# A change to a kernel

A Trainium2 kernel in Tile. Each change is traced through the code before it is run; then its result is given, and at the end why.

## The inputs

From the reference program:

~~~python
D_MODEL = 1024
BATCH = 1
SEQ = 256
DEPTH = 2
CONV_DIM = 512
CONV_WIDTH = 3
RET_HEADS = 4
RET_HEAD_DIM = 128
RET_DIM = RET_HEADS * RET_HEAD_DIM
GLA_HEADS = 4
GLA_KEY_HEAD_DIM = 64
GLA_VAL_HEAD_DIM = 128
GLA_KEY_DIM = GLA_HEADS * GLA_KEY_HEAD_DIM
GLA_VAL_DIM = GLA_HEADS * GLA_VAL_HEAD_DIM
GLA_GATE_RANK = 16
GLA_GATE_TAU = 16.0
N_BRANCHES = 3
CHUNK = 64
D_FF = (((8 * D_MODEL + 2) // 3 + 255) // 256) * 256
ROPE_BASE = 10000.0
EPS = 1e-6
IN_COLS = 3 * CONV_DIM + 4 * RET_DIM + 2 * GLA_KEY_DIM + 2 * GLA_VAL_DIM + GLA_GATE_RANK + N_BRANCHES * D_MODEL
GRID_W = 64
CTX_LEN = 256
CONV_K = 31
MLSTM_HEADS = 4
MLSTM_DIM = 1024
MLSTM_HEAD_DIM = MLSTM_DIM // MLSTM_HEADS
MLSTM_CHUNK = 64
M_INIT = -1e30
ATTN_HEADS = 8
ATTN_KV_HEADS = 2
ATTN_GROUP = ATTN_HEADS // ATTN_KV_HEADS
ATTN_HEAD_DIM = 64
ATTN_DIM = ATTN_HEADS * ATTN_HEAD_DIM
KV_DIM = ATTN_KV_HEADS * ATTN_HEAD_DIM
Q_BLOCK = 128
ROPE_THETA = 10000.0
D_FF_2 = 2816
FFN_CONV_K = 3
N_BRANCH = 3
def setup_inputs(seed=0):
    out = dict(first_inputs(seed))
    for name, value in second_inputs(seed + 1).items():
        if name != "x":
            out[name + "_2"] = value
    return out
def setup_inputs(seed=0):
    import zlib
    import numpy as np
    out = dict(_drawn_inputs(seed))
    spreads = {}
    factors = {'ada_b_2': 4.141,
     'norm1_w_2': 8.0,
     'norm2_w_2': 8.0,
     'branch_gate_b_2': 8.0,
     'conv_dw_b_2': 8.0,
     'conv_ln_w_2': 8.0,
     'conv_ln_b_2': 8.0,
     'mlstm_norm_w_2': 8.0,
     'q_norm_w_2': 8.0,
     'k_norm_w_2': 8.0,
     'ffn_conv_b_2': 8.0}
    for name, (base, spread) in spreads.items():
        noise = np.random.default_rng([zlib.crc32(name.encode()), seed]).standard_normal(out[name].shape)
        drawn = base * np.exp(spread * noise) if base else spread * noise
        out[name] = jnp.asarray(drawn.astype(out[name].dtype))
    for name, factor in factors.items():
        out[name] = (out[name] * factor).astype(out[name].dtype)
    return out
~~~

## The kernel

This version passes the check below. Parts that the changes do not touch are left out, as marked.

~~~python
import math
from contextlib import ExitStack
import numpy as np
import concourse.bass as bass
from concourse import mybir
F32 = mybir.dt.float32
F32R = mybir.dt.float32r
I32 = mybir.dt.int32
U8 = mybir.dt.uint8
AF = mybir.ActivationFunctionType
ALU = mybir.AluOpType
AX = mybir.AxisListType
SEQ = 256
D = 1024
NK = 8
EPS = 1e-6
MAGIC = 12582912.0
# ... lines 18 to 24 stand in the diff
GQ, GK, GV, GR, GA, GT = 3584, 3840, 4096, 4608, 5120, 5136
X, C, BOTH = (0,), (1,), (0, 1)
def _bits(value, width, count):
    from fractions import Fraction
    parts, rest = [], Fraction(value)
    for _ in range(count):
        if rest == 0:
            parts.append(0.0)
            continue
        e = math.floor(math.log2(abs(float(rest))))
        q = Fraction(2) ** (e - width + 1)
        part = (abs(rest) // q) * q * (1 if rest > 0 else -1)
        parts.append(float(part))
        rest -= part
    return parts
def _two_pi():
    from fractions import Fraction
    return 2 * Fraction(31415926535897932384626433832795028841971693993751058209749445923, 10**64)
class Vectors:
    def __init__(self):
        self.at, self.cols, self.n = {}, [], 0
    def add(self, name, a):
        a = np.asarray(a)
        if a.ndim == 1:
            a = a.reshape(-1, 128)
        self.at[name] = (self.n, a.shape[0])
        self.n += a.shape[0]
        self.cols.append(a)
    def array(self):
        return np.ascontiguousarray(np.concatenate(self.cols, 0).T)
class Stream:
    def __init__(self, total):
        self.specs, self.at, self.off, self.total = [], {}, 0, total
    def add(self, *spec):
        if spec not in self.at:
            self.at[spec] = self.off
            self.specs.append(spec)
            self.off += 128 * spec[3] * spec[5]
            assert self.off <= self.total
        return self.at[spec]
    def array(self, inputs):
        assert self.off == self.total, (self.off, self.total)
        out = np.empty(self.total, np.float32)
        at = 0
        for name, l, r0, kt, c0, width in self.specs:
            n = 128 * kt * width
            w = inputs[name][l, r0 : r0 + 128 * kt]
            if isinstance(c0, tuple):
                w = np.concatenate([w[:, c : c + n_] for c, n_ in c0], 1)
            else:
                w = w[:, c0 : c0 + width]
            out[at : at + n].reshape(128, kt, width)[:] = w.reshape(kt, 128, width).transpose(1, 0, 2)
            at += n
        return out
class Kern:
    TEMPS = set(
        "acc sq xw r2 mn ab E ql kl on yt cu cy ang kk k1 x1 gm ga fc ft dp lns ct cg qn kd pT pr pre lf F m nA mh adr fc s1".split()
# ... lines 82 to 89 stand in the diff
        self.taps = taps or {}
        self.parts = parts
# ... lines 92 to 98 stand in the diff
        self.ada_run = self.ada_steps()
        self.ada_done = self.ada_goal = 0
        self.beats = 0
    def nm(self, s):
        self.uid += 1
        return f"{s}{self.uid}"
    def u(self, name, dt=F32, n=512):
        if name in self.TEMPS:
            t = self.p_t.tile([128, 512], dt, tag="t", name=self.nm(name))
        else:
            t = self.p_u.tile([128, 512], dt, tag="u", name=self.nm(name))
        return t if n == 512 else t[:, 0:n]
    def uh(self, name, dt=F32):
        t = self.halves.pop((name, dt), None)
        if t is not None:
            return t[:, 256:512]
        t = self.halves[name, dt] = self.u(name, dt)
        return t[:, 0:256]
    def un(self, name, n, dt=F32):
        return self.u(name, dt) if n == 512 else self.uh(name, dt)
    def bu(self, name, dt=F32):
        return self.p_p.tile([128, 512], dt, tag="mp", name=self.nm(name))
    def hu(self, name, dt=F32R):
        return self.p_h.tile([128, 512], dt, tag="h", name=self.nm(name))
    def sm(self, name, n=16):
        return self.p_s.tile([128, 16], F32, tag="s", name=self.nm(name))[:, 0:n]
    def mm(self, name):
        return self.p_ps.tile([128, 512], F32, tag="mm", name=self.nm(name))
    def aux(self, name):
        return self.p_aux.tile([128, 512], F32, tag="aux", name=self.nm(name))
    def pv(self, name):
        return self.p_pv.tile([128, 512], F32, tag="pv", name=self.nm(name))
    def col(self, name, i=0):
        at, n = self.vec.at[name]
        return self.vecs[:, at + i : at + i + 1]
    def cols(self, name):
        at, n = self.vec.at[name]
        return self.vecs[:, at : at + n]
    def tap(self, name, ap):
        if name in self.taps:
            self.nc.sync.dma_start(self.taps[name], ap)
    def load(self, at, n, stream="stream"):
        if at == 0 and stream == "stream" and self.early is not None:
            raw, self.early = self.early, None
            return raw
        with self.tc.high_priority(offset=self.PRE_DMA):
            raw = self.p_w.tile([128, 1024], F32, tag="raw", name=self.nm("raw"), bufs=self.RAW)[:, 0:n]
            self.nc.sync.dma_start(raw, self.d[stream][at : at + 128 * n].rearrange("(p n) -> p n", p=128))
        return raw
    def halve(self, raw, n):
        nc = self.nc
        with self.tc.high_priority(offset=self.PRE_SPLIT):
# ... lines 151 to 159 stand in the diff
        raw = self.load(self.stream.add(name, l, r0, kt, c0, width), n)
        return [t.rearrange("p (k c) -> p k c", k=kt) for t in self.halve(raw, n)]
    def mmT(self, out, w, xh, xl, cs=slice(0, 128), first=True, last=True, mid=None):
        wh, wl = w
        kt = len(xh)
        mm = self.nc.tensor.matmul
        for k in range(kt):
            mm(out, wh[:, k, cs], xh[k], start=first and k == 0, stop=False)
        for k in range(kt):
            if mid and k == kt // 2:
                mid()
            mm(out, wl[:, k, cs], xh[k], start=False, stop=False)
        for k in range(kt):
            mm(out, wh[:, k, cs], xl[k], start=False, stop=last and k == kt - 1)
    def mmK(self, out, w, xh, xl, first=True, last=True):
        wh, wl = w
        kt = len(xh)
        mm = self.nc.tensor.matmul
        for k in range(kt):
            mm(out, xh[k], wh[:, k, :], start=first and k == 0, stop=False)
        for k in range(kt):
            mm(out, xh[k], wl[:, k, :], start=False, stop=False)
        for k in range(kt):
            mm(out, xl[k], wh[:, k, :], start=False, stop=last and k == kt - 1)
    def rsqrt(self, y, x, n):
        V = self.nc.vector
        t = self.sm("rst", n)
        V.tensor_scalar(y.bitcast(I32), x.bitcast(I32), 1, None, ALU.logical_shift_right)
        V.tensor_scalar(y.bitcast(I32), y.bitcast(I32), -1, 0x5F3759DF, ALU.mult, ALU.add)
        for _ in range(3):
            V.tensor_tensor(out=t, in0=y, in1=y, op=ALU.mult)
            V.scalar_tensor_tensor(t, t, -0.5, x, ALU.mult, ALU.mult)
            V.scalar_tensor_tensor(y, t, 1.5, y, ALU.add, ALU.mult)
# ... lines 193 to 210 left out
        V = nc.vector
        ps = self.aux("st")
        n = parts[0].shape[-1] // 128
        for i, p in enumerate(parts):
            for tt in range(n):
                nc.tensor.matmul(ps[:, 2 * tt : 2 * tt + 2], p[:, tt * 128 : (tt + 1) * 128], mean_ones, start=i + tt == 0, stop=i == len(parts) - 1 and tt == n - 1)
        return self.rs_diags(ps[:, 0 : 2 * n : 2])
    def rs_pair(self, x, scale):
        V = self.nc.vector
        n = x.shape[-1]
        h, y, t = self.sm("ms", n), self.sm("rs", n), self.sm("rst", n)
        V.tensor_scalar(h, x, -0.5 * scale, -0.5 * EPS, ALU.mult, ALU.add)
        V.tensor_scalar(y.bitcast(I32), h.bitcast(I32), -0.5, float(0x5F3759DF - 0x40000000 - 0x400000), ALU.mult, ALU.add)
        for _ in range(3):
            for tt in range(n):
                c = slice(tt, tt + 1)
                V.scalar_tensor_tensor(t[:, c], y[:, c], h[:, c], y[:, c], ALU.mult, ALU.mult)
            V.scalar_tensor_tensor(y, t, 1.5, y, ALU.add, ALU.mult)
        return y
    def rs_diags(self, x):
        self.rsy = y = self.rs_pair(x, 1.0)
        dg = [self.dgt() for _ in range(x.shape[-1])]
        for tt in range(len(dg)):
            self.nc.vector.tensor_scalar(dg[tt], self.ident, y[:, tt : tt + 1], None, ALU.mult)
        return dg
    def spread(self, dg):
        ps = self.aux("rsb")
        for t in range(len(dg)):
            self.nc.tensor.matmul(ps[:, t * 128 : (t + 1) * 128], self.ones, dg[t], start=True, stop=True)
        return ps[:, 0 : 128 * len(dg)]
    def setup(self, es):
        tc, nc, d = self.tc, self.nc, self.d
        MS = bass.MemoryType
        self.PRE_DMA, self.PRE_SPLIT, self.PRE_SOON, self.PRE_NORM = 600, 80, 150, 300
        self.p_c = es.enter_context(tc.tile_pool(name="pc", bufs=1))
# ... lines 246 to 252 stand in the diff
        self.p_k = pool("pk", 1)
        self.p_v = pool("pv", 5)
        self.p_kc = pool("pkc", 4)
        self.p_p = pool("pp", 4)
        self.p_z = pool("pz", 2)
        self.p_g2 = pool("pg2", 2)
        self.p_ps = es.enter_context(tc.tile_pool(name="pps", bufs=3, space=MS.PSUM))
        self.p_aux = es.enter_context(tc.tile_pool(name="paux", bufs=3, space=MS.PSUM))
        self.p_pv = es.enter_context(tc.tile_pool(name="ppv", bufs=2, space=MS.PSUM))
        c = self.p_c
        self.xc = c.tile([128, 8, 512], F32, name="xc")
        self.vecs = c.tile([128, self.vec.n], F32, name="vecs")
        self.c2 = c.tile([128, 16], F32, name="c2")
        with tc.high_priority(offset=5000):
            nc.sync.dma_start(self.vecs[:, 0:8], d["vecs"][:, 0:8])
            for j in range(4):
                nc.sync.dma_start(self.x_pair(j), d["xT"][256 * j : 256 * j + 256].rearrange("(k p) t -> p k t", p=128))
                if j == FIRST and "b1" in self.parts:
                    self.early = self.load(self.stream.add("w_in", 0, 0, 3, ((GV, 256), (GA, 16)), 272), 816)
        nc.scalar.dma_start(self.c2, d["c2"])
        nc.scalar.dma_start(self.vecs[:, 8:], d["vecs"][:, 8:])
        self.mats = c.tile([128, 128], F32, name="mats")
        nc.scalar.dma_start(self.mats, d["ident"])
        self.ident = self.mats
        self.one256 = c.tile([128, 256], F32, name="one256")
        nc.gpsimd.memset(self.one256, 1.0)
        self.ones = self.one256[:, 0:128]
        self.m1024 = c.tile([128, 2], F32, name="m1024")
        nc.gpsimd.memset(self.m1024, 1.0 / 1024)
        self.modc = c.tile([128, 8, 46], F32, name="modc")
        nc.gpsimd.memset(self.modc, 0.0)
        self.pick = c.tile([128, 16], F32, name="pick")
        nc.vector.tensor_reduce(self.pick, self.ident.rearrange("p (j r) -> p r j", j=4)[:, 0:16], AX.X, ALU.add)
# ... lines 286 to 290 left out
        nc.scalar.activation(th, c2, AF.Tanh, scale=0.5)
# ... lines 292 to 345 left out
    def b1_tables(self):
# ... lines 347 to 349 left out
        V = nc.vector
# ... lines 351 to 358 left out
        def rnd(dst, src, scale):
            V.tensor_scalar(dst, src, scale, MAGIC, ALU.mult, ALU.add)
            V.tensor_scalar(dst, dst, MAGIC, None, ALU.subtract)
# ... lines 362 to 364 left out
        A = _bits(big, 5, 9)
# ... lines 366 to 405 left out
    def b1_norm(self, wname):
        A, V = self.nc.scalar, self.nc.vector
        st = {}
        hl = [(self.u("xh", F32R), self.u("xl", F32R)) for _ in range(4)]
        with self.tc.high_priority(offset=self.PRE_NORM):
            for j, (hi, lo) in enumerate(hl):
                for a in range(2):
                    sl, k = slice(a * 256, a * 256 + 256), 2 * j + a
                    A.activation(hi[:, sl], self.xc[:, k, 0:256], AF.Copy, scale=self.col(wname, k))
        with self.soon():
            for j, (hi, lo) in enumerate(hl):
                for a in range(2):
                    sl, k = slice(a * 256, a * 256 + 256), 2 * j + a
                    V.scalar_tensor_tensor(lo[:, sl], self.xc[:, k, 0:256], self.col(wname, k), hi[:, sl].bitcast(F32), ALU.mult, ALU.subtract)
        self.later("norm", self.b1_norm_rest(wname, st))
        return (*self.pairs(hl), st)
    def b1_norm_rest(self, wname, st):
        A, V = self.nc.scalar, self.nc.vector
# ... lines 424 to 435 left out
                A.activation(t[:, a * 256 : a * 256 + 256], self.xc[:, 2 * j + a, 0:256], AF.Copy, scale=self.col(wname, 2 * j + a))
            xw.append(t)
        yield from self.until(now + self.T2)
        hl = [(self.hu("hh"), self.hu("hl")) for _ in range(4)]
        with self.tc.high_priority(offset=self.PRE_NORM):
            rs = self.spread(dg)
            st["rs"] = self.u("rsc", n=256)
            A.activation(st["rs"], rs, AF.Copy)
            for j in range(4):
                v3 = xw[j].rearrange("p (a t) -> p a t", a=2)
                V.tensor_tensor(out=v3, in0=rs[:, None, :].to_broadcast([128, 2, 256]), in1=v3, op=ALU.mult)
                A.activation(hl[j][0], xw[j], AF.Copy)
            for j in range(4):
                V.tensor_tensor(out=hl[j][1], in0=xw[j], in1=hl[j][0].bitcast(F32), op=ALU.subtract)
        st["HL"] = self.pairs(hl)
        yield
    def scaled(self, out, ps, st, by=1.0):
        rs = st["rs"][:, None, :].to_broadcast([128, 2, 256])
        v3 = lambda t: t.rearrange("p (a t) -> p a t", a=2)
        self.nc.vector.scalar_tensor_tensor(v3(out), v3(ps), by, rs, ALU.mult, ALU.mult)
    def b1_post(self, wname, proj):
        nc = self.nc
        A, V, G = nc.scalar, nc.vector, nc.gpsimd
        ms = []
        def pairs():
            for j in range(4):
                ps = proj(j)
                t = self.gu("mo")
                with self.tc.high_priority(offset=self.PRE_NORM):
                    yield ps.rearrange("p (a t) -> p a t", a=2)
                    for a in range(2):
                        A.activation(t[:, a * 256 : a * 256 + 256], ps[:, a * 256 : a * 256 + 256], AF.Copy, scale=self.col(wname, 2 * j + a))
                ms.append(t.rearrange("p (a t) -> p a t", a=2))
# ... lines 469 to 475 stand in the diff
        add = lambda e, j: e.tensor_tensor(out=self.x_pair(j), in0=ms[j], in1=self.x_pair(j), op=ALU.add)
        with self.tc.high_priority(offset=self.PRE_NORM):
            mult(0)
            mult(1)
            add(G, 1)
            add(V, 0)
            mult(2)
            add(G, 2)
            mult(3)
            add(V, 3)
    def hl(self, src, name, scale=None, new=None):
        nc = self.nc
        hi, lo = [(new or self.u)(name + x, F32R) for x in "hl"]
        if scale is None:
            nc.scalar.activation(hi, src, AF.Copy)
            nc.vector.tensor_tensor(out=lo, in0=src, in1=hi.bitcast(F32), op=ALU.subtract)
        else:
            nc.scalar.activation(hi, src, AF.Copy, scale=scale)
            nc.vector.scalar_tensor_tensor(lo, src, scale, hi.bitcast(F32), ALU.mult, ALU.subtract)
        return hi, lo
    def b1_pairT(self, l, c0, H, L, name="w_in"):
        ps = self.mm("pj")
        if name in ("w_out", "w_out_2"):
            ws = [self.chunk(name, l, 0, 8, c0 + a * 128, 128) for a in range(2)]
            for k in (slice(0, 6), slice(6, 8)):
                for a, (wh, wl) in enumerate(ws):
                    self.mmT(ps[:, a * 256 : a * 256 + 256], (wh[:, k], wl[:, k]), H[k], L[k], first=k.start + a == 0, last=k.stop + a == 9)
                self.tick()
            return ps
        for a in range(2):
            w = self.chunk(name, l, 0, 8, c0 + a * 128, 128)
            self.mmT(ps[:, a * 256 : a * 256 + 256], w, H, L)
            self.tick()
# ... lines 509 to 512 left out
        ps = self.mm("pk")
# ... lines 514 to 521 left out
        ps = [bank("pk"), bank("pk")]
# ... lines 523 to 530 left out
        ps = self.aux("ga")
# ... lines 532 to 535 left out
        ps = self.mm("dn")
# ... lines 537 to 543 left out
    def silu_gate(self, ps, name="sg"):
        nc = self.nc
        t = self.u(name)
        nc.scalar.activation(t, ps, AF.Tanh, scale=0.5)
        nc.vector.scalar_tensor_tensor(t, t, 1.0, ps, ALU.add, ALU.mult)
        return t
    def b1_layer(self, l, ahead):
        nc = self.nc
        V, A, G, T = nc.vector, nc.scalar, nc.gpsimd, nc.tensor
# ... lines 553 to 558 left out
        self.drain("norm")
        H, L = st["HL"]
# ... lines 561 to 587 left out
        self.drain("conv")
        for nm, c0 in (("q", RQ), ("k", RK)):
            for g in range(2):
# ... lines 591 to 593 left out
                bc = lambda t, lo=0, hi=128: t[lo:hi, None, :].to_broadcast([hi - lo, 2, 256])
                v = lambda t, lo=0, hi=128: t[lo:hi].rearrange("p (a t) -> p a t", a=2)
# ... lines 596 to 598 left out
                G.tensor_tensor(out=t1, in0=t1, in1=t2, op=ALU.add)
# ... lines 600 to 607 left out
        for g in range(2):
# ... lines 609 to 613 left out
            G.memset(z[:, :, 0:2], 0.0)
# ... lines 615 to 624 left out
            yA.append(self.hl(y, "ya"))
        macc = [None] * 4
        def gates(b, j):
            ps = self.b1_pairT(l, GT + 1024 * b + 256 * j, H, L)
            t = self.gu("gt")
            A.activation(t, ps, AF.Tanh, scale=0.5)
            return t
        def branch(b, j, y, gt):
# ... lines 633 to 642 left out
            else:
                (V if b == 2 else G).tensor_tensor(out=macc[j], in0=macc[j], in1=gt, op=ALU.add)
# ... lines 645 to 647 left out
        self.drain("ret")
        for j in range(4):
            branch(1, j, yB, gB[j])
            if j == 0:
                gB.append(gates(1, 3))
        gC = [gates(2, j) for j in range(3)]
        self.drain("gla")
        mh, ml = [], []
        for j in range(4):
            branch(2, j, yC, gC[j])
            if j == 0:
                gC.append(gates(2, 3))
            hi, lo = self.u("mgh", F32R), self.u("mgl", F32R)
            A.activation(hi, macc[j], AF.Copy, scale=0.5)
            V.scalar_tensor_tensor(lo, macc[j], 0.5, hi.bitcast(F32), ALU.mult, ALU.subtract)
            for a in range(2):
                mh.append(hi[:, a * 256 : a * 256 + 256])
                ml.append(lo[:, a * 256 : a * 256 + 256])
        self.b1_post(f"norm_mix_post{l}", lambda j: self.b1_pairT(l, 256 * j, mh, ml, "w_out"))
        self.tap(f"b1mix{l}", self.xc)
        self.ada_phase(1 + l)
        H, L, st = self.b1_norm(f"norm_ffn_pre{l}")
        ah, al = [], []
        first = [self.b1_pairT(l, 256 * j, H, L, n) for j, n in ((0, "w_ffn_gate"), (0, "w_ffn_up"), (1, "w_ffn_gate"))]
        self.drain("norm")
        H, L = st["HL"]
        for j in range(B1_FF // 2):
            pg = first[2 * j] if j < 2 else self.b1_pairT(l, 256 * j, H, L, "w_ffn_gate")
            if j < 2:
                t = self.u("s2")
                self.scaled(t, pg, st)
                pg = t
            s = self.silu_gate(pg, "s1")
            pu = self.b1_pairT(l, 256 * j, H, L, "w_ffn_up") if j else first[1]
# ... lines 682 to 688 stand in the diff
        if l:
            self.ada_end()
        ahead()
        def down(j):
            ps = self.down(l, j, ah, al, "w_ffn_down")
            if j == 3 and l == 0:
                self.ada_end()
            return ps
        self.b1_post(f"norm_ffn_post{l}", down)
        self.tap(f"b1ffn{l}", self.xc)
    def gla_decay(self, l, ga, gla):
        nc = self.nc
        V, A, T = nc.vector, nc.scalar, nc.tensor
        a2 = self.a2[:, l]
        t = self.u("ga", n=256)
        A.activation(t[0:16], self.turned(ga), AF.Copy)
        ga = t
        yield
        pl = self.aux("gl")
        for a in range(2):
            T.matmul(pl[:, a * 256 : a * 256 + 256], a2[:, a * 128 : a * 128 + 128], ga[0:16], start=True, stop=True)
        mn, ab = self.u("mn"), self.u("ab")
        for a in range(2):
            sl = slice(a * 256, a * 256 + 256)
            A.activation(ab[:, sl], pl[:, sl], AF.Abs, bias=self.col(f"gla_b{l}", a))
            V.tensor_scalar(mn[:, sl], pl[:, sl], self.col(f"gla_b{l}", a), 0.0, ALU.add, ALU.min)
        A.activation(ab, ab, AF.Exp, scale=-1.0)
        A.activation(ab, ab, AF.Ln, bias=1.0)
        V.tensor_tensor(out=mn, in0=mn, in1=ab, op=ALU.subtract)
        cum = self.u("cum")
        for a in range(2):
            sl = slice(a * 256, a * 256 + 256)
            V.tensor_tensor_scan(cum[:, sl], self.one256, mn[:, sl], 0.0, ALU.mult, ALU.add)
        gla["cum"] = cum
        yield
    def gla_scores(self, gla):
        nc = self.nc
        V, A, G, T = nc.vector, nc.scalar, nc.gpsimd, nc.tensor
# ... lines 727 to 731 left out
        for i, h in enumerate(lv):
            if h is None:
                q, k = gq, gk
            else:
# ... lines 736 to 739 left out
                V.tensor_tensor(out=e4, in0=c4, in1=c4[:, :, h - 1 : h].to_broadcast([128, 2 * n, 2 * h]), op=ALU.subtract)
# ... lines 741 to 744 left out
                G.tensor_tensor(out=k, in0=gk, in1=e, op=ALU.mult)
# ... lines 746 to 769 left out
    def gn_finish(self, o_tok, wname, sg, center, name, res):
        nc = self.nc
        V, A, T = nc.vector, nc.scalar, nc.tensor
        on = []
        for tt in range(2):
# ... lines 775 to 777 left out
            if center:
# ... lines 779 to 781 left out
                V.tensor_tensor(out=c3, in0=o3, in1=mu[:, :, None].to_broadcast([128, 4, 128]), op=ALU.subtract)
# ... lines 783 to 795 left out
        for g in range(2):
# ... lines 797 to 802 left out
            hi, lo = self.u(name + "h", F32R), self.u(name + "l", F32R)
            for a in range(2):
                sl = slice(a * 256, a * 256 + 256)
                w = self.col(wname, 2 * g + a)
                A.activation(hi[:, sl], t[:, sl], AF.Copy, scale=w)
                V.scalar_tensor_tensor(lo[:, sl], t[:, sl], w, hi[:, sl].bitcast(F32), ALU.mult, ALU.subtract)
            res.append((hi, lo))
            yield
    def ret_scores(self, rot, st):
        nc = self.nc
        V, T = nc.vector, nc.tensor
        st["P"] = []
        for h in range(4):
# ... lines 816 to 821 left out
            p = self.bu("rp")
# ... lines 823 to 826 left out
    def ret_out(self, l, st, rv, sgr, out):
        T = self.nc.tensor
# ... lines 829 to 840 left out
    def gla_out(self, l, st, gv, sgg, out):
        T = self.nc.tensor
# ... lines 843 to 865 left out
    def drain(self, lane):
        for g in self.lanes[lane]:
            for _ in g:
                self.now += 1
        self.lanes[lane] = []
# ... lines 871 to 892 left out
        V = nc.vector
# ... lines 894 to 915 left out
    def b2_norm(self, key, l, i, s, at=(4, 6), both=False, keep=None):
        nc = self.nc
        V, A = nc.vector, nc.scalar
# ... lines 919 to 935 left out
        if not both:
            H, L = self.pairs([(self.hu("hh"), self.hu("hl")) for _ in range(4)])
        else:
            if s:
                kc = lambda: self.p_kc.tile([128, 512], F32R, tag="kc", name=self.nm("kc"))
                self.shared = [self.hu("hh") for _ in range(8)], [self.hu("hl") if k < 4 else kc() for k in range(8)]
            H, L = [[t[:, c] for t in ts] for ts in self.shared]
# ... lines 943 to 949 left out
        for k in range(8):
            x = xw[k // 2][:, k % 2 * 256 : k % 2 * 256 + 256]
            V.scalar_tensor_tensor(L[k], x, b(k), H[k].bitcast(F32), ALU.add, ALU.subtract)
# ... lines 953 to 957 left out
        ps = self.mm("pj")
# ... lines 959 to 989 left out
    def tok(self, l, c0, S):
        if len(S) == 1:
            return {S[0]: self.b1_tok(l, c0, *self.feats(S), "w_in_2")}
        H, L = self.shared
# ... lines 994 to 1003 left out
    def split(self, units, S, scale, new):
        A, V = self.nc.scalar, self.nc.vector
        m = 2 // len(S)
        H, L = [], []
        for i, t in enumerate(units):
            hi, lo = new("yh", F32R), self.u("yl", F32R)
            n = m if callable(scale) else 1
            for b in range(n):
                sl = slice(512 * b // n, 512 * (b + 1) // n)
                sc = scale(i * m + b) if callable(scale) else scale
                A.activation(hi[:, sl], t[:, sl], AF.Copy, scale=sc)
                V.scalar_tensor_tensor(lo[:, sl], t[:, sl], sc, hi[:, sl].bitcast(F32), ALU.mult, ALU.subtract)
            for b in range(m):
                sl = slice(512 * b // m, 512 * (b + 1) // m)
                H.append(hi[:, sl])
                L.append(lo[:, sl])
        return H, L
    def pairs(self, hl):
        H, L = [], []
        for hi, lo in hl:
            for a in range(2):
                H.append(hi[:, a * 256 : a * 256 + 256])
                L.append(lo[:, a * 256 : a * 256 + 256])
# ... lines 1027 to 1031 left out
        for ps in self.proj(l, 512 + 256 * g, S, X):
# ... lines 1033 to 1036 left out
        for u, ps in enumerate(self.proj(l, 256 * g, S, X)):
# ... lines 1038 to 1042 left out
    def conv_taps(self, l, g, S, z, dw):
        nc = self.nc
        V, A, G = nc.vector, nc.scalar, nc.gpsimd
        both = len(S) == 2
        for u in range(len(z)):
            d0, d1 = (self.gu if both else self.u)("dw"), self.u("dv")
            dw.append(d0)
            for unit, sl, a in self.blocks(S):
# ... lines 1051 to 1057 left out
                A.activation(v(d1[:, sl]), src(CD), AF.Copy, scale=w(CD))
                for t in range(1, CD):
                    V.scalar_tensor_tensor(v(d0[:, sl]), src(t), w(t), v(d0[:, sl]), ALU.mult, ALU.add)
                    q = CD + t
                    if q < CK:
                        p = self.u("dp") if both else self.uh("dp")
                        A.activation(v(p), src(q), AF.Copy, scale=w(q))
                        G.tensor_tensor(out=d1[:, sl], in0=d1[:, sl], in1=p, op=ALU.add)
# ... lines 1066 to 1070 left out
    def conv_norm(self, l, S, dw):
        nc = self.nc
        V, A, G, T = nc.vector, nc.scalar, nc.gpsimd, nc.tensor
        both = len(S) == 2
        s = self.u("lns")
        G.tensor_tensor(out=s, in0=dw[0], in1=dw[1], op=ALU.add)
# ... lines 1077 to 1092 left out
        for i, t in enumerate(dw):
# ... lines 1094 to 1099 left out
            else:
                G.tensor_tensor(out=parts[-1], in0=parts[-1], in1=sq, op=ALU.add)
# ... lines 1102 to 1118 left out
        A, V = self.nc.scalar, self.nc.vector
# ... lines 1120 to 1130 left out
    def attn_heads(self, i, q, y, nh, s):
        V, G = self.nc.vector, self.nc.gpsimd
        a4 = lambda t: t[:, 0 : 2 * nh * 64].rearrange("p (s h d) -> p s h d", s=2, h=nh)
        a3 = lambda t: t[:, 0 : 2 * nh * 64].rearrange("p (h d) -> p h d", d=64)
        V.tensor_tensor(out=a3(q), in0=a3(q), in1=y[:, :, None].to_broadcast([128, 2 * nh, 64]), op=ALU.mult)
        if s == 1:
            G.tensor_tensor(out=a3(q), in0=a3(q), in1=self.wrow[i][:, None, :].to_broadcast([128, 2 * nh, 64]), op=ALU.mult)
            return
        r = self.u("sq")
        tb = lambda cs, lo, hi: self.tabs[:, i, cs, :, None, lo:hi].to_broadcast([128, 2, nh, hi - lo])
        G.tensor_tensor(out=a4(r)[:, :, :, 0:32], in0=a4(q)[:, :, :, 32:64], in1=tb(1, 0, 32), op=ALU.mult)
        G.tensor_tensor(out=a4(r)[:, :, :, 32:64], in0=a4(q)[:, :, :, 0:32], in1=tb(1, 32, 64), op=ALU.mult)
        V.tensor_tensor(out=a4(q), in0=a4(q), in1=tb(0, 0, 64), op=ALU.mult)
        V.tensor_tensor(out=a4(q), in0=a4(q), in1=a4(r), op=ALU.add)
    def attn_keys(self, l, S):
        return {s: self.attn_key(s, ps) for s, ps in self.tok(l, 1024 + 3072 + 1024 + 16 + 512, S).items()}
    def attn_key(self, s, ps):
        nc = self.nc
        A, G, T = nc.scalar, nc.gpsimd, nc.tensor
# ... lines 1150 to 1159 left out
        for r in range(2):
            G.tensor_copy(kd.rearrange("p (s h r d) -> p s h r d", s=2, h=2, r=2)[:, :, :, r, :], k4)
# ... lines 1162 to 1171 left out
    def attn_queries(self, l, S):
        nc = self.nc
        A, T = nc.scalar, nc.tensor
# ... lines 1175 to 1199 left out
    def attention(self, qT, kv, out, pool, scores):
        nc = self.nc
        V, A, T = nc.vector, nc.scalar, nc.tensor
        nk = 2 * len(kv)
        for i in range(4):
            c = i // 2
            hi, lo = out(i)
# ... lines 1207 to 1239 left out
            A.activation(hi, po[:, 0:256], AF.Copy)
            V.tensor_tensor(out=lo, in0=po[:, 0:256], in1=hi.bitcast(F32), op=ALU.subtract)
    def soon(self):
        return self.tc.high_priority(offset=self.PRE_SOON)
    def dgt(self):
        return self.p_s.tile([128, 128], F32, tag="dg", name=self.nm("dg"), bufs=4)
# ... lines 1246 to 1253 left out
    def mlstm_gate_rows(self, l, s, m, cols, rows):
        nc = self.nc
        V, A, G, T = nc.vector, nc.scalar, nc.gpsimd, nc.tensor
        pre = self.uh("pre")
        at, _ = self.vec.at[f"mlstm_gate_b{l}"]
# ... lines 1259 to 1267 left out
        A.activation(ab, ab, AF.Exp, scale=-1.0)
        A.activation(ab, ab, AF.Ln, bias=1.0)
        V.tensor_tensor(out=lf, in0=lf, in1=ab, op=ALU.subtract)
        F, a, m, Am = self.uh("F")[0:36], self.uh("F")[0:36], self.uh("m")[0:36], self.uh("m")[0:36]
        for t in (F, Am):
            G.memset(t, 0.0)
# ... lines 1274 to 1286 left out
        V.tensor_tensor(out=a, in0=pi_, in1=F, op=ALU.subtract)
# ... lines 1288 to 1290 left out
        if rows is not None:
            V.tensor_tensor(out=m, in0=F, in1=Am, op=ALU.add)
            G.memset(rows.bitcast(F32), 0.0)
            A.activation(rows[0:36], Am, AF.Copy)
            V.tensor_tensor(out=rows[64:100], in0=Am, in1=rows[0:36].bitcast(F32), op=ALU.subtract)
# ... lines 1296 to 1309 left out
        A = nc.scalar
        k = []
        for ps in self.proj(l, 2048 + h * 256, S, self.feats(S)):
# ... lines 1313 to 1333 left out
        for ps in self.proj(l, 1024 + h * 256, S, X):
            q.append(self.u("mq"))
            nc.vector.tensor_copy(q[-1], ps)
        ps = self.proj(l, 4096 + h * 256, S, X)
# ... lines 1338 to 1344 left out
    def mlstm_scan(self, h, q, og, own, rows, other):
        nc = self.nc
        V, A, T = nc.vector, nc.scalar, nc.tensor
# ... lines 1348 to 1352 left out
        A.activation(nA, pb, AF.Copy, scale=-1.0)
        sets = ([other] if other else []) + [own]
        P = []
        for k, v, cols in sets:
# ... lines 1357 to 1362 left out
            for dr in range(2):
                p = self.bu("mp")
# ... lines 1365 to 1420 left out
        ps = self.aux("mt")
# ... lines 1422 to 1426 left out
    def gu(self, name, dt=F32):
# ... lines 1428 to 1430 left out
    def b2_mixer(self, l, ahead):
        nc = self.nc
        V, A, G = nc.vector, nc.scalar, nc.gpsimd
# ... lines 1434 to 1438 left out
        def head(h, T):
# ... lines 1440 to 1445 left out
            T = tuple(s for s in T if s in S)
# ... lines 1447 to 1456 left out
        def gate(b, j):
            g = []
            for u, ps in enumerate(self.proj(l, GT + 1024 * b + 256 * j, S, self.feats(S))):
                new = self.gu if l or b != 1 or j == 0 else self.u
# ... lines 1461 to 1466 left out
        def branch(b, j, Y, name, g):
            for u, ps in enumerate(self.proj(l, 256 * j, S, Y, name)):
                t = g[u]
                V.scalar_tensor_tensor(t, t, 1.0, ps, ALU.add, ALU.mult)
                if b != 1:
                    m = macc[j][u]
                    (V if b == 2 else G).tensor_tensor(out=m, in0=m, in1=t, op=ALU.add)
# ... lines 1474 to 1483 left out
        feats = lambda key: self.drain("norm")
        feats(1)
        self.later("norm", self.b2_norm("x", l, 0, 0, (3, 4) if l else (3, 5), True))
# ... lines 1487 to 1506 left out
        def attend():
            for s in S[::-1]:
                kvs = [kv[1]] if s else [kv[1], kv[0]]
                self.later("attc" if s else "attn", self.attention(qT[s], kvs, out_att(s), self.u if l else self.bu if s else self.vu, self.aux if l or s else self.pv))
# ... lines 1511 to 1513 left out
        self.drain("mlstm")
        Y = [], []
        for h in range(4):
            new = self.u if l else self.vu if h < 2 else self.bu
# ... lines 1518 to 1521 left out
                gs.append(gate(1, j + 2))
            branch(1, j, Y, "w_mlstm_out_2", gs[j])
        if not l:
            attend()
        self.drain("conv")
        Y = self.split(dw, S, 0.5, self.u)
        gs = [gate(0, j) for j in range(2)]
        for j in range(4):
            if j in (1, 2):
                gs.append(gate(0, j + 1))
            branch(0, j, Y, "w_conv_out_2", gs[j])
        gs = [gate(2, j) for j in range(2)]
        self.drain("attc")
        self.drain("attn")
        Y = [], []
        for i in sorted(yatt):
            for y, t in zip(Y, yatt[i]):
                y.extend([t] if not l else [t[:, 0:256], t[:, 256:512]])
        M = [], []
        for j in range(4):
            if j in (1, 2):
                gs.append(gate(2, j + 1))
            branch(2, j, Y, "w_attn_out_2", gs[j])
            for a, b in zip(M, self.split(macc[j], S, 0.5, self.u if l else self.vu if j < 2 else self.bu)):
                a.extend(b)
        for s in S[::-1]:
            Ms = [[t[:, s * 256 : s * 256 + 256] for t in ts] for ts in M] if not l else M
            for j in range(4):
                self.b2_residual(l, s, j, self.b2_pairT(l, 256 * j, *Ms, "w_out_2"), 16)
            ahead(s)
    def b2_residual(self, l, s, j, ps, gi):
        for a in range(2):
            k = 2 * j + a
# ... lines 1555 to 1573 stand in the diff
        A, V, T = self.nc.scalar, self.nc.vector, self.nc.tensor
        H, L = [], []
        with self.tc.high_priority(offset=self.PRE_NORM):
            for j in range(4):
                hi = self.p_v.tile([128, 2, 258], F32R, tag="v", name=self.nm("xh"))
                sh = self.mods[:, l, 24 + 2 * j : 26 + 2 * j, 0:1]
                A.activation(hi[:, :, 256:257], sh, AF.Copy)
                V.tensor_tensor(out=hi[:, :, 257:258], in0=sh, in1=hi[:, :, 256:257].bitcast(F32), op=ALU.subtract)
                H += [hi[:, a] for a in range(2)]
                lo = self.bu("xl", F32R)
                L += [lo[:, a * 256 : a * 256 + 256] for a in range(2)]
            for k in range(8):
                A.activation(H[k][:, 0:256], self.xc[:, k, 0:256], AF.Copy, scale=self.m1[:, 1, 0, k : k + 1])
            for k in range(8):
                V.scalar_tensor_tensor(L[k], self.xc[:, k, 0:256], self.m1[:, 1, 0, k : k + 1], H[k][:, 0:256].bitcast(F32), ALU.mult, ALU.subtract)
        out = {}
        for i, f in enumerate(tiles):
            ps = out[f] = (self.pv if i < 2 else self.mm)("pj")
            wh, wl = self.chunk("ffn_w_up_2", l, 0, 8, 128 * f, 128)
            for k in range(8):
                T.matmul(ps[:, 0:258], wh[:, k], H[k], start=k == 0, stop=False)
            for k in range(8):
                T.matmul(ps[:, 0:256], wh[:, k], L[k], start=False, stop=False)
            for k in range(8):
                T.matmul(ps[:, 0:258], wl[:, k], H[k], start=False, stop=k == 7)
            self.tick()
        return out
    def b2_ffn(self, l):
        A, V = self.nc.scalar, self.nc.vector
        rs, act = [], []
        self.later("norm", self.b2_norm("x", l, 1, 0, FAT, keep=rs))
        first = self.b2_first(l, (0, 1, 22, 23))
        self.drain("norm")
        H, L = self.norms["x"]
        views = [(a, lambda t, a=a: t[:, a * 256 : a * 256 + 256]) for a in range(2)]
        for j in range(11):
            c = []
            for f in (2 * j, 22 + 2 * j):
                if j == 0:
                    ps = self.u("fr")
                    for a, v in views:
                        p, m = first[f + a], self.sm("fs", 4)
                        V.tensor_tensor(out=v(ps), in0=p[:, 0:256], in1=rs[0], op=ALU.mult)
                        A.activation(m[:, 0:2], p[:, 256:258], AF.Copy, accum_out=m[:, 2:3])
                        A.activation(v(ps), v(ps), AF.Identity, bias=m[:, 2:3])
                else:
# ... lines 1620 to 1626 stand in the diff
            self.b2_residual(l, 0, j, ps, 40)
            self.nc.sync.dma_start(self.d["outT"][256 * j : 256 * j + 256].rearrange("(k p) t -> p k t", p=128), self.x_pair(j))
    def b2_ffn_both(self, l, latent, prep, ahead):
        V = self.nc.vector
        both, parts = slice(0, 512), [slice(0, 256), slice(256, 512)]
        H, L = self.shared
        act = []
        def ticks(n):
            for _ in range(n):
                self.tick()
                self.ada_beat()
        def up(f, sl, t):
            ps = self.mm("pj")
            n = (sl.stop - sl.start) // 256
            w = self.chunk("ffn_w_up_2", l, 0, 8, 128 * f, 128)
            self.mmT(ps[:, sl], w, [h[:, sl] for h in H], [h[:, sl] for h in L])
            self.ffn_conv(l, f, ps, t, [(0, lambda t: t[:, sl].rearrange("p (s t) -> p s t", s=n))])
            ticks(n)
        def gate(a, g):
            i, m = len(act), len(act) % 11
            if i < 11:
                new = self.gu if m < 3 else self.bu if m < 5 else self.u
            else:
                new = self.u if m < 5 or m == 10 else self.gu if m < 8 else self.bu
            act.append(self.hl(self.ffn_gate(a, g), "fa", 0.5, new))
        def tile(i):
            t = [self.u("fc") for _ in range(2)]
            for f, x in zip((i, 22 + i), t):
                up(f, both, x)
            gate(*t)
        def down(r0, j, s=None):
            ps = [self.mm("dn")]
            if s is None:
# ... lines 1660 to 1676 left out
                    x = self.xc[:, k, parts[s]]
                    V.scalar_tensor_tensor(x, ps[a][:, parts[s]], self.mods[:, l, 40 + k, s : s + 1], x, ALU.mult, ALU.add)
        early = [[self.u("fk") for _ in range(2)] for _ in range(3)]
        for i in range(3):
            for f, x in zip((i, 22 + i), early[i]):
                up(f, parts[1], x)
        latent()
        for i in range(3):
            for f, x in zip((i, 22 + i), early[i]):
                up(f, parts[0], x)
            gate(*early[i])
        for i in range(3, 12):
            tile(i)
        for j in range(4):
            down(0, j)
        for i in range(12, 22):
            tile(i)
        prep()
        for j in range(4):
            down(11, j, 1)
        ahead()
        for j in range(4):
            down(11, j, 0)
    def b2_start(self):
        self.b2_setup()
        self.b2_prep(0)
        self.later("norm", self.b2_norm("c", 0, 0, 1, both=True))
    def b2(self):
        def ahead(*a):
            self.later("norm", self.b2_norm(*a))
        def prep():
            self.ada_end()
            self.b2_prep(1)
# ... lines 1710 to 1716 stand in the diff
        self.tap("b2ffn0", self.xc)
        self.b2_mixer(1, lambda s: None)
        self.tap("b2mix1", self.xc)
        self.b2_ffn(1)
    def run(self, es):
        tc, nc = self.tc, self.nc
        self.setup(es)
        with tc.high_priority(offset=5000):
            nc.scalar.activation(self.sm("warm", 2), self.m1024, AF.Copy)
        if "b1" in self.parts:
            self.b1_setup()
            for l in range(2):
                self.b1_layer(l, self.b2_start if l and "b2" in self.parts else lambda: None)
        if "b2" in self.parts:
            self.b2()
        else:
            nc.sync.dma_start(self.d["outT"].rearrange("(k p) t -> p k t", p=128), self.xc[:, :, 0:256])
def vectors(i):
    v = Vectors()
    v.add("norm_mix_pre0", i["norm_mix_pre"][0])
    inv = (10000.0 ** -(np.arange(64) / 64)).astype(np.float32)
    v.add("inv_freq", np.concatenate([inv, inv]))
    def rows(a):
        z = np.zeros((a.shape[1], 128), np.float32)
        z[:, : a.shape[0]] = a.T
        return z
    for l in range(2):
        for n in ("norm_mix_pre", "norm_mix_post", "norm_ffn_pre", "norm_ffn_post", "ret_gn_w", "gla_gn_w"):
            if f"{n}{l}" not in v.at:
                v.add(f"{n}{l}", i[n][l])
        v.add(f"conv_w{l}", i["conv_w"][l].reshape(-1))
        v.add(f"gla_b{l}", i["gla_b_a"][l])
        v.add(f"ada_b{l}", i["ada_b_2"][l])
# ... lines 1750 to 1797 left out
def build(inputs, taps=None, parts=("b1", "b2")):
# ... lines 1799 to 1817 left out
    d["stream"] = nc.dram_tensor("stream", [stream.total], F32, kind="ExternalInput").ap()
# ... lines 1819 to 1824 left out
    with tile.TileContext(nc) as tc:
        with ExitStack() as es:
            Kern(tc, d, vec, stream, ada, tp, parts).run(es)
# ... lines 1828 to 1836 left out
~~~

## The check

Each version is built for the chip and then run in the instruction-level simulator with its race detector on. The run must end, and the outputs must be finite and agree with the reference within bounds. A version can fail by a data race, a semaphore race, a deadlock, NaN or inf, wrong values, a read of memory that it has not written, or a refusal by the build. The simulator fills memory that was never written with NaN and refuses most reads of bytes that still belong to an earlier tile. Tile gives a tile its slot at its first write; tiles of one tag take their slots in the order in which the code first writes them, while other ready work may be reordered; a deadlock over slots is found when the kernel is built.

## Change 1, to the kernel above

~~~diff
--- before.py
+++ after.py
@@ -18,7 +18,7 @@
 B1_FF = 22
 B2_FF = 22
 CK = 31
-CD = 21
+CD = 25
 FIRST = 1
 FAT = (1, 2)
 CU, CB, CC, RQ, RK, RV, RG = 0, 512, 1024, 1536, 2048, 2560, 3072
@@ -82,8 +82,7 @@
     )
     ADA = 4
     T1, T2 = 2, 4
-    RAW = 5
-    SPARE = 3
+    RAW = 6
     def __init__(self, tc, d, vec, stream, ada_stream, taps=None, parts=("b1", "b2")):
         self.tc, self.nc, self.d, self.vec = tc, tc.nc, d, vec
         self.stream, self.ada_stream = stream, ada_stream
@@ -92,7 +91,6 @@
         self.uid = 0
         self.halves = {}
         self.norms = {}
-        self.spare = 0
         self.shared = self.early = None
         self.now = 0
         self.lanes = {"norm": [], "ret": [], "gla": [], "conv": [], "attn": [], "attc": [], "mlstm": []}
@@ -151,9 +149,7 @@
             hi = self.p_w.tile([128, 1024], F32R, tag="whi", name=self.nm("whi"))[:, 0:n]
             lo = self.p_w.tile([128, 1024], F32R, tag="wlo", name=self.nm("wlo"))[:, 0:n]
             nc.scalar.activation(hi, raw, AF.Copy)
-            e = nc.gpsimd if self.spare else nc.vector
-            self.spare = max(self.spare - 1, 0)
-            e.tensor_tensor(out=lo, in0=raw, in1=hi.bitcast(F32), op=ALU.subtract)
+            nc.vector.tensor_tensor(out=lo, in0=raw, in1=hi.bitcast(F32), op=ALU.subtract)
         return hi, lo
     def chunk(self, name, l, r0, kt, c0, width):
         n = kt * width
@@ -246,7 +242,7 @@
         self.p_w = es.enter_context(tc.tile_pool(name="pw", bufs=3))
         self.p_s = es.enter_context(tc.tile_pool(name="psm", bufs=11))
         self.p_h = es.enter_context(tc.tile_pool(name="ph", bufs=12))
-        self.p_u = es.enter_context(tc.tile_pool(name="pu", bufs=22))
+        self.p_u = es.enter_context(tc.tile_pool(name="pu", bufs=20))
         self.p_t = es.enter_context(tc.tile_pool(name="pt", bufs=7))
         self.p_g = es.enter_context(tc.tile_pool(name="pg", bufs=6))
         pool = lambda n, b: es.enter_context(tc.tile_pool(name=n, bufs=b))
@@ -469,7 +465,6 @@
         parts = self.squares(pairs(), False)
         with self.tc.high_priority(offset=self.PRE_NORM):
             dg = self.rs_cols(parts, self.m1024)
-        self.spare = self.SPARE
         with self.tc.high_priority(offset=self.PRE_NORM):
             rs = self.spread(dg)
         mult = lambda j: V.tensor_tensor(out=ms[j], in0=rs[:, None, :].to_broadcast([128, 2, 256]), in1=ms[j], op=ALU.mult)
@@ -682,7 +677,7 @@
             V.tensor_tensor(out=s, in0=pu, in1=s, op=ALU.mult)
             if j == 0:
                 self.scaled(s, s, st)
-            hi, lo = self.hl(s, "f", 0.5)
+            hi, lo = self.hl(s, "f", 0.5, self.bu if j < 2 else self.u)
             for a in range(2):
                 ah.append(hi[:, a * 256 : a * 256 + 256])
                 al.append(lo[:, a * 256 : a * 256 + 256])
@@ -1555,19 +1550,17 @@
             x = self.xc[:, k, s * 256 : s * 256 + 256]
             self.nc.vector.scalar_tensor_tensor(x, ps[:, a * 256 : a * 256 + 256], self.mods[:, l, gi + k, s : s + 1], x, ALU.mult, ALU.add)
     def ffn_conv(self, l, f, ps, t, views):
-        V, A, G = self.nc.vector, self.nc.scalar, self.nc.gpsimd
-        e = self.u("fc")
+        V, A = self.nc.vector, self.nc.scalar
         for i, v in views:
             w = lambda k: self.col(f"ffn_conv_w{l}", k * 44 + f + i)
             A.activation(v(t), v(ps), AF.Identity, scale=w(1), bias=self.col(f"ffn_conv_b{l}", f + i))
             V.scalar_tensor_tensor(v(t)[..., 1:256], v(ps)[..., 0:255], w(0), v(t)[..., 1:256], ALU.mult, ALU.add)
-            A.activation(v(e)[..., 0:255], v(ps)[..., 1:256], AF.Copy, scale=w(2))
-            G.tensor_tensor(out=v(t)[..., 0:255], in0=v(e)[..., 0:255], in1=v(t)[..., 0:255], op=ALU.add)
+            V.scalar_tensor_tensor(v(t)[..., 0:255], v(ps)[..., 1:256], w(2), v(t)[..., 0:255], ALU.mult, ALU.add)
     def ffn_gate(self, a, g):
-        V, A, G = self.nc.vector, self.nc.scalar, self.nc.gpsimd
+        V, A = self.nc.vector, self.nc.scalar
         th = self.u("ft")
         A.activation(th, g, AF.Tanh, scale=0.5)
-        G.tensor_tensor(out=a, in0=a, in1=g, op=ALU.mult)
+        V.tensor_tensor(out=a, in0=a, in1=g, op=ALU.mult)
         V.scalar_tensor_tensor(th, th, 1.0, a, ALU.add, ALU.mult)
         return th
     def b2_first(self, l, tiles):
@@ -1620,7 +1613,7 @@
                     ps = self.b2_pairT(l, 128 * f, H, L, "ffn_w_up_2")
                 c.append(self.u("fc"))
                 self.ffn_conv(l, f, ps, c[-1], views)
-            act.append(self.hl(self.ffn_gate(*c), "fa", 0.5))
+            act.append(self.hl(self.ffn_gate(*c), "fa", 0.5, self.gu if j < 3 else self.u))
         H, L = self.pairs(act)
         for j in range(4):
             ps = self.down(l, j, H, L, "ffn_w_down_2")
@@ -1710,7 +1703,7 @@
         if "b1" not in self.parts:
             self.ada_prep()
             self.b2_start()
-        self.b2_mixer(0, lambda s: (self.drain("norm"), ahead("x", 0, 1, 0, (2, 3), True)) if s == 0 else ahead("c", 0, 1, 1, (4, 6), True))
+        self.b2_mixer(0, lambda s: (self.drain("norm"), ahead("x", 0, 1, 0, (3, 5), True)) if s == 0 else ahead("c", 0, 1, 1, (4, 6), True))
         self.tap("b2mix0", self.xc)
         self.ada_phase(4)
         self.b2_ffn_both(0, lambda: self.drain("norm"), prep, lambda: ahead("c", 1, 0, 1, (4, 6), True))
~~~

### Trace

1. The diff in order.
 - `CD` 21 to 25: the split of the 31 conv taps between `d0` and `d1`.
 - `RAW` 5 to 6: tag "raw" in `p_w`. `SPARE` is removed.
 - `self.spare = 0` is removed from `__init__`.
 - `halve`: the `lo` subtract is always on VectorE.
 - `pu` 22 to 20 slots of [128, 512] F32.
 - `b1_post`: the `self.spare` assignment is removed.
 - `b1_layer`: the "f" pairs of j = 0, 1 go to `bu` (tag "mp", 4 slots), the rest to `u`.
 - `ffn_conv`: temp `e` and the GpSimd add become one VectorE operation that reads `ps`.
 - `ffn_gate`: the product moves to VectorE.
 - `b2_ffn`: "fa" pairs of j < 3 go to `gu` (pool `pg`, 6 slots).
 - `b2`: the schedule pair (2, 3) becomes (3, 5).

2. `CD`. Does each tap still occur once? `src(CD)` starts `d1` with tap 25. `for t in range(1, CD)` puts taps 1..24 on `d0`; t = 1 also gives q = 26, t = 5 gives q = 30, and t = 6 gives q = 31, refused by `if q < CK`. So `d1` has taps 25..30. Before, it had 21..30. The start of `d0` is in left-out lines; the loop needs it to hold tap 0 in both versions. The number of "dp" temps falls from nine per block to five, so `p_t` is less pressed. Tap indices stay under 31.

3. `RAW` and `pu` space. One raw tile is 1024 x 4 = 4096 bytes per partition, added once. Two u tiles are 2 x 512 x 4 = 4096 bytes, removed. The net is 0 bytes. The raw tiles are loaded through `bufs=self.RAW` and mostly read by `halve`; one more slot only loosens their order.

4. Names. Does anything printed still read `self.spare` or `SPARE`? The three uses (init, `halve`, `b1_post`) all go. `halve` now writes `lo` with `raw` and `hi` in SBUF on VectorE, which the former `else` branch did for most calls. `hi` is produced by ScalarE; Tile tracks that read after write across engines. In `ffn_conv`, `V, A = ...` drops `G`, and the new body has no `G`; the same holds in `ffn_gate`.

5. `ffn_conv` operands. The new operation is `V.scalar_tensor_tensor(v(t)[..., 0:255], v(ps)[..., 1:256], w(2), v(t)[..., 0:255], ALU.mult, ALU.add)`. The Trainium skill's PSUM page allows a VectorE instruction one tensor input from PSUM: `ps` is that one, and `t` is SBUF. `w(2)` is a [128, 1] column of `vecs`, SBUF. Output 255 columns, inputs 255. The arithmetic is t[i] += w2·ps[i+1], which `e` carried before. The preceding VectorE operation writes `t[..., 1:256]`, which this reads on the same engine. The VectorE page warns that the drain does not make that safe without a semaphore; Tile records the overlap on `t` and generates the waits, so it is ordered. The output equals `in1` address for address, no shifted overlap.

 For `up(f, parts[1], x)`, sl is 256..512, n = 1: `v` gives [128, 1, 256] and `ps` was written over the same `sl`. With `both`, n = 2, and the slices stay inside each 256 block. With `b2_ffn` j = 0, `ps` is the SBUF tile "fr": two SBUF tensor inputs, both starting at partition 0, so the quadrant hang does not arise. GpSimd never touched `ps` either way.

6. Temps. Is removing `e` neutral for slots? "fc" is in `TEMPS`, so `e` came from `p_t` with 7 slots; now each tile takes two fc, one ft. Less pressure, and the in-order first writes of tag "t" lose only members.

7. `b1_layer` FFN slots. `B1_FF // 2` = 11. All 22 hi/lo tiles live until `down`. Before: 22 in 22 u slots. Now j = 0 gives fh, fl and j = 1 two more, four in "mp" with 4 slots; j = 2..10 gives 18 in u of 20. Other u tiles during the loop: "rsc", last read by `self.scaled(s, s, st)` at j = 0, and "s2" at j = 0, 1, read by `silu_gate`. The xh/xl eight are read by the `first` matmuls, done before j = 0 completes. "s1" is in TEMPS. At j = 2, the earlier u tiles can all be released by work ahead in code; at j = 10, 18 are held. It fits with two to spare, against none before.

 Are the four "mp" slots free at j = 0? The printed `bu` writers in this block are `ret_scores` ("rp", one per head), and their readers in the ret lane end by `self.drain("ret")`. So they are free. `bu` has signature (name, dt), as `(new or self.u)(name + x, F32R)` needs.

8. After the loop for l = 1, `ahead()` runs `b2_start` before `down`. Could it take "mp" while the four f tiles wait for `down`? The generator `b2_norm("c", ..., both=True)` with s = 1 takes `hu` and the `pkc` pool in its printed lines. `b2_setup` and `b2_prep` are left out, so any `bu` there is not visible. On u there are now 2 free slots where the passing version had 0 with 22 held, so a u request there is easier than before. The next printed `bu` uses are in `b2_mixer`, after `down`. No cycle is visible. For l = 0, `ret_scores` of layer 1 takes "mp" after `down` in code, and the data it needs depends on `down` anyway.

9. `b2_ffn_both` under 20 u. Early: 6 "fk". Group one: m = 0..2 `gu` (6), 3..4 `bu` (4), 5..10 u (12); act 11 has i = 11, m = 0, u (2). That is 14 u at `down(0, j)`, and even with 6 fk counted it is 20. Group two: m 0..4 and 10 in u, 12 tiles, with the first 12 released by `down(0, ...)`. gu m = 5..7 is 6, reused after the first `down`. It fits.

10. `b2_ffn`. j = 0..2: 6 tiles in `pg`, 6 slots; j = 3..10: 16 in u. "fr" takes two u at j = 0, and the tile in `rs` is left out. At most 19 if all were held together. Earlier `gu` tiles belong to the layer 1 mixer gates, read by the `branch` calls before this code; nothing printed in `b2_ffn` takes `gu` otherwise. The body of `gu` is partly left out, but its header takes `dt` and `b2_ffn_both` already passes it as `new`. Closed.

11. Do the mixers fit in 20 u? In layer 0's block, mgh/mgl take 8, yC 4, and yA/yB 8 tiles are read by branches 0 and 1 earlier in code. Branch 2 needs yC 4 + 8 = 12, inside 20. At `b2_mixer` l = 1, `M` takes 8 u (4 pairs); attention outputs use a left-out `out_att`. mLSTM `Y` for l = 1 uses `self.u`. The full peak of the mixer cannot be formed because `head`, `kv` and `conv` lines are left out. This stays the open risk, a deadlock over slots.

12. Schedule (3, 5). `b2_norm` takes similar pairs elsewhere, (4, 6) and (3, 5). For s = 0 `self.drain("norm")` finishes context first, then queues x. The 6 early `up` calls read only `parts[1]`, one tick each, six ticks, so delays 3 and 5 fall within them; `latent()` then drains before any `up(f, parts[0], x)`. The shared x half is written before its reader in code for either pair. Closed.

13. Weighing: bytes balance exactly, the dropped u slots are matched by tiles moved to pools idle at that point, and the VectorE rewrite computes the same sum. The riskiest new access is the "mp" allocation of f tiles held over `ahead()`, closed on printed lines by `b2_norm` drawing on `hu` and `pkc`. The unformed u peak in the mixers is the residue, as a deadlock. The forecast is that the version passes.

Verdict before the run: it passes the check (chance of passing: 85 in 100).

### Result

The version passed the check.

## Why change 1 passed

A near version deadlocked:

~~~text
DeadlockException: Deadlock detected!
Tile fah4241_27246 (needed by I-27248, InstActivation from kernel.py::488) is waiting for a slot of tag 'u' of pool 'pu' (bufs=20); all of that tag's slots are held by fah4051_25806, fah4070_25950, fah4089_26094, fah4108_26238, fah4127_26382, fah4146_26526, fah4165_26670, fah4184_26814, fah4203_26958, fah4222_27102, fal4052_25807, fal4071_25951, fal4090_26095, fal4109_26239, fal4128_26383, fal4147_26527, fal4166_26671, fal4185_26815, fal4204_26959, fal4223_27103.
[cut]
~~~

From that version to this one:

~~~diff
--- before.py
+++ after.py
@@ -83,5 +83,5 @@
     ADA = 4
     T1, T2 = 2, 4
-    RAW = 5
+    RAW = 6
     def __init__(self, tc, d, vec, stream, ada_stream, taps=None, parts=("b1", "b2")):
         self.tc, self.nc, self.d, self.vec = tc, tc.nc, d, vec
@@ -1614,5 +1614,5 @@
                 c.append(self.u("fc"))
                 self.ffn_conv(l, f, ps, c[-1], views)
-            act.append(self.hl(self.ffn_gate(*c), "fa", 0.5))
+            act.append(self.hl(self.ffn_gate(*c), "fa", 0.5, self.gu if j < 3 else self.u))
         H, L = self.pairs(act)
         for j in range(4):
~~~

The place most likely to break is the feed-forward loop of `b2_ffn`. It builds 11 hi/lo pairs, 22 tiles, and only after the loop do `H, L = self.pairs(act)` and `self.down(l, j, H, L, "ffn_w_down_2")` read them. None can be released earlier, while `pu` has shrunk from 22 slots to 20.

The line that keeps it right is `act.append(self.hl(self.ffn_gate(*c), "fa", 0.5, self.gu if j < 3 else self.u))`. Three pairs, 6 tiles, go to `pg`, whose `bufs=6` holds them; the mixer gates that used `gu` earlier are read before this code. The other 8 pairs put 16 tiles into 20 slots.

The near version lacks that argument, so every pair went to `u`. Its message lists ten `fah` and ten `fal` tiles as the holders of all 20 slots, and `fah4241_27246`, the eleventh hi tile, waiting. Each holder is read by all four `down` calls, whose sums also need the eleventh pair; with three `mm` slots the fourth sum cannot start until one of the others ends, so nothing frees a slot. The kernel before the change kept the same plain call and was protected by `bufs=22`. `RAW` belongs to another pool and plays no part in the message. The deciding rule, tiles of one tag sharing `bufs` slots until their readers finish, is shown by the message together with the code.

On a chip. No chip run of this version is shown, and a pass in the simulator leaves that open.

The trace in hindsight. The forecast was right. Step 10 decided it: 6 tiles in `pg`, 16 in `u`. Step 13 ranks the "mp" tiles as riskiest, whereas the near run failed at the `b2_ffn` pairs.

One statement is false. Step 7 says "rsc", "last read by `self.scaled(s, s, st)` at j = 0"; `if j < 2` runs `self.scaled(t, pg, st)` at j = 1 too, so the last read is at j = 1. The count of 18 held at j = 10 stands.

Step 12's "delays 3 and 5 fall within them" guesses at left-out `b2_norm` lines, and steps 8 and 11 left `b2_setup`, `b2_prep` and the mixer peak open. The pass settles, since the build finds a deadlock over slots, that none arises there.

To carry over. When a pool is cut, count every tile that stays live until a reader placed after the loop, and check that the tiles moved to another pool fit its slots and that its earlier users are finished.
